# A change to a kernel

A Trainium2 kernel in raw Bass. Each change is traced through the code before it is run; then its result is given, and at the end why.

## The inputs

From the reference program:

~~~python
D_MODEL = 1024
BATCH = 1
SEQ = 1024
DEPTH = 1
ATTN_HEADS = 8
ATTN_HEAD_DIM = 64
ATTN_V_DIM = 2 * ATTN_HEAD_DIM
ROPE_THETA = 500000.0
ROPE_DIM = ATTN_HEAD_DIM // 4
Q_BLOCK = 128
GMLP_WIDTH = D_MODEL
GMLP_GROUPS = 8
GMLP_GROUP_DIM = GMLP_WIDTH // GMLP_GROUPS
GMLP_CHUNK = 128
PEER_HEADS = 8
PEER_KEYS = 128
PEER_EXPERTS = PEER_KEYS * PEER_KEYS
PEER_TOPK = 16
PEER_QDIM = 256
PEER_HALF = PEER_QDIM // 2
PEER_TOKEN_BLOCK = 128
NORM_EPS = 1e-6
N_MOD = 6
Q_COLS = ATTN_HEADS * 2 * ATTN_HEAD_DIM
K_COLS = ATTN_HEADS * 2 * ATTN_HEAD_DIM
V_COLS = ATTN_HEADS * ATTN_V_DIM
Z_COLS = 2 * GMLP_WIDTH
GATE_COLS = 2 * D_MODEL
IN_COLS = Q_COLS + K_COLS + V_COLS + Z_COLS + GATE_COLS
SPLITS = [Q_COLS, Q_COLS + K_COLS, Q_COLS + K_COLS + V_COLS, Q_COLS + K_COLS + V_COLS + Z_COLS]
kernel_name = "hybrid_diffattn_gmlp_peer_encoder"
~~~

The reference program's inputs, by name, type and shape:

~~~text
x: float32 [1, 1024, 1024]
c: float32 [1, 1024]
positions: int32 [1, 1024]
w_ada: float32 [1, 1024, 6144]
b_ada: float32 [1, 6144]
g_pre_mix: float32 [1, 1024]
g_post_mix: float32 [1, 1024]
w_in: float32 [1, 1024, 7168]
lambda_q1: float32 [1, 64]
lambda_k1: float32 [1, 64]
lambda_q2: float32 [1, 64]
lambda_k2: float32 [1, 64]
g_subln: float32 [1, 128]
w_attn_branch: float32 [1, 1024, 1024]
gmlp_ln_g: float32 [1, 1024]
gmlp_ln_b: float32 [1, 1024]
w_spatial: float32 [1, 8, 128, 128]
b_spatial: float32 [1, 8, 128]
w_gmlp_branch: float32 [1, 1024, 1024]
w_out: float32 [1, 1024, 1024]
g_pre_ffn: float32 [1, 1024]
g_post_ffn: float32 [1, 1024]
w_peer_q: float32 [1, 1024, 2048]
peer_sub_keys: float32 [1, 8, 2, 128, 128]
peer_u: float32 [1, 16384, 1024]
peer_v: float32 [1, 16384, 1024]
~~~

## The kernel

This version passes the check below. Parts that the changes do not touch are left out, as marked.

~~~python
import math
from contextlib import ExitStack
import numpy as np
import concourse.bass as bass
from concourse import mybir
F32 = mybir.dt.float32
F32R = mybir.dt.float32r
F16 = mybir.dt.float16
I32 = mybir.dt.int32
U32 = mybir.dt.uint32
ALU = mybir.AluOpType
ACT = mybir.ActivationFunctionType
AXX = mybir.AxisListType.X
P = 128
T = 1024
D = 1024
KT = D // P
TB = T // P
HALF = 512
# ... lines 20 to 23 left out
KEYS = 128
# ... lines 25 to 32 left out
ND = 4
NG = TB - ND
EARLY_DOTS = 144
Q0, K0, V0, ZU0, ZV0, GA0, GG0 = 0, 8, 16, 24, 32, 40, 48
class Layer:
# ... lines 38 to 53 left out
    def build(self):
        nc = self.nc
        with self.ctx:
# ... lines 57 to 72 left out
            self.route_scr = self.scratch("route_scratch", [KEYS, P, HALF])
            self.h2_scr = self.scratch("token_rows_scratch", [NG, P, D])
# ... lines 75 to 115 left out
    def conditioning(self, x):
# ... lines 117 to 129 left out
        with ExitStack() as s:
# ... lines 131 to 141 left out
            with nc.Block() as block:
# ... lines 143 to 169 left out
                def _(dve):
# ... lines 171 to 187 left out
                    link(dve.tensor_scalar(turns[:], turns[:], magic, None, ALU.subtract))
# ... lines 189 to 191 left out
                    for part in (c1, c2, c3):
                        link(dve.scalar_tensor_tensor(ang[:], turns[:], -part, ang[:], ALU.mult, ALU.add))
# ... lines 194 to 214 left out
                    link(dve.tensor_tensor(self.lam[:], lam2[:, 2:3], lam2[:, 3:4], ALU.subtract))
                    link(dve.tensor_scalar(self.lam[:], self.lam[:], LAMBDA_INIT, None, ALU.add))
    def broadcast_rows(self, pe, to, diag):
        for half in range(2):
            last = pe.matmul(to[half], self.ones_head[:], diag[:, half * HALF:(half + 1) * HALF], start=True, stop=True)
        return last
    def mean_square(self, name, src, rstd, sq, total=None, summed_before=False):
# ... lines 222 to 232 left out
        with ExitStack() as c:
# ... lines 234 to 237 left out
            with nc.Block() as block:
                @block.scalar
                def _(act):
# ... lines 241 to 248 left out
                    act.activation(rstd[:], ps[:, 2:4].rearrange("p b t -> p (b t)"), ACT.Copy).then_inc(copied, 1)
# ... lines 250 to 285 left out
    def rms_modulate(self, name, x, gain, shift, hi, lo, summed_before=False):
# ... lines 287 to 291 left out
        with ExitStack() as s:
# ... lines 293 to 295 left out
            with nc.Block() as block:
                @block.vector
                def _(dve):
# ... lines 299 to 303 left out
                    for k in range(KT):
# ... lines 305 to 307 left out
                        dve.tensor_tensor(lo[:, k], sq[:, k % 2], hi[:, k].bitcast(F32), ALU.subtract).then_inc(lo_done, 1)
                @block.scalar
                def _(act):
                    for k in range(KT):
# ... lines 312 to 314 left out
                        act.activation(hi[:, k], sq[:, k % 2], ACT.Copy).then_inc(hi_done, 1)
    def product3(self, pe, out, w_hi, w_lo, x_hi, x_lo, start, stop):
        pe.matmul(out, w_hi, x_hi, start=start, stop=False)
        pe.matmul(out, w_hi, x_lo, start=False, stop=False)
        return pe.matmul(out, w_lo, x_hi, start=False, stop=stop)
    def projection(self, name, wt, first, x_hi, x_lo, tiles, act_out=None, dve_out=None, pe_after=None, dve_after=None, pool_program=None,
                   segments=None, rows=None):
# ... lines 322 to 330 left out
        with ExitStack() as c:
# ... lines 332 to 335 left out
            per_tile, row_base = rows or (0, 0)
            if rows:
# ... lines 338 to 346 left out
            with nc.Block() as block:
                @block.sync
                def _(sp):
# ... lines 350 to 363 left out
                    if rows:
# ... lines 365 to 367 left out
                def _(act):
                    def split(j, s):
                        act.wait_ge(loaded[s], j * 8 + (16 - 8 * s))
                        act.wait_ge(product, j + 1)
                        act.activation(flat(w_hi, s), raw[:, s], ACT.Copy).then_inc(w_hi_done, 1)
                    def empty(j, s, own):
                        for i in range(per_tile):
# ... lines 375 to 377 left out
                            act.activation(r_out[:, slot], r_ps[slot], ACT.Copy).then_inc(r_copied, 1)
# ... lines 379 to 383 left out
                    for s in range(2):
                        split(s, s)
                    for begin, end, own, _ in segments:
                        with act.Fori(begin // 2, min(end // 2, turns - 1)) as it:
                            for s in range(2):
                                empty(it * 2 + s, s, own)
                                split(it * 2 + (2 + s), s)
# ... lines 391 to 393 left out
                def _(dve):
                    dve.sem_inc(w_split, 2)
                    def split(j, s):
                        dve.wait_ge(w_hi_done, j + 1)
                        dve.tensor_tensor(flat(w_lo, s), raw[:, s], flat(w_hi, s).bitcast(F32), ALU.subtract).then_inc(w_split, 1)
# ... lines 399 to 402 left out
                    for s in range(2):
                        split(s, s)
                    if dve_after is None:
                        for begin, end, _, own in segments:
                            with dve.Fori(begin // 2, min(end // 2, turns - 1)) as it:
                                for s in range(2):
                                    empty(it * 2 + s, s, own)
                                    split(it * 2 + (2 + s), s)
                        for s in range(2):
                            empty(tiles - 2 + s, s, own)
                    else:
                        empty(0, 0, dve_out)
                        split(2, 0)
                        with dve.Fori(0, turns - 2) as it:
                            for s in range(2):
                                empty(it * 2 + (1 + s), 1 - s, dve_out)
                                split(it * 2 + (3 + s), 1 - s)
                                dve_after(dve, it * 2 + s, s)
                        empty(tiles - 3, 1, dve_out)
                        split(tiles - 1, 1)
# ... lines 423 to 429 left out
                def _(pe):
                    pe.sem_inc(product, 2)
                    pe.sem_inc(emptied, 2)
                    if rows:
# ... lines 434 to 437 left out
                    def tile(j, s):
# ... lines 439 to 441 left out
                        for half in range(2):
                            t = slice(half * HALF, (half + 1) * HALF)
                            for k in range(KT):
                                if half * KT + k in rows_at:
                                    turn_rows(j, s, rows_at.index(half * KT + k))
                                last = self.product3(pe, self.psum[:, 2 * s + half], w_hi[:, s, k], w_lo[:, s, k],
# ... lines 448 to 473 left out
    def attention(self, h_hi, h_lo):
# ... lines 475 to 480 left out
        KK, QQ, VV = range(3)
# ... lines 482 to 504 left out
        with ExitStack() as c:
# ... lines 506 to 514 left out
            plain = self.sb(c, "att_plain", [P, 2, HALF])
            swung = self.sb(c, "att_swung", [P, HALF])
            prob = self.sb(c, "att_prob", [P, 2, T])
            amap = self.sb(c, "att_map", [P, 2, T])
            a_hi = self.sb(c, "att_a_hi_t", [P, KT, HALF], F32R)
            a_lo = self.sb(c, "att_a_lo_t", [P, KT, HALF], F32R)
# ... lines 521 to 523 left out
            o = self.sb(c, "att_o", [P, HALF])
            flat = lambda t, s: t[:, s].rearrange("p k n -> p (k n)")
            cols = lambda half: slice(half * HALF, (half + 1) * HALF)
# ... lines 527 to 546 left out
            SPLITS = {0: (QQ, 0), 2: (VV, 0), 4: (KK, 1)}
            with nc.Block() as block:
# ... lines 549 to 558 left out
                def _(act):
                    def split_weights(g, i):
# ... lines 561 to 563 left out
                        act.activation(flat(w_hi, r), raw[:], ACT.Copy).then_inc(w_hi_done, 1)
                    def copy(g, e):
                        act.wait_ge(projected, g.at(6, e + 5))
                        act.wait_ge(x_split, g.at(6, e + 5))
                        act.activation(plain[:, e % 2], job, ACT.Copy).then_inc(copied, 1)
                    def high(g, e):
                        i, half = HALVES[e]
                        if i == VV:
                            act.wait_ge(prepared, g.at(6, e + 1))
                            act.activation(v_hi[:, g.par, cols(half)], job, ACT.Copy).then_inc(x_hi_done, 1)
                        else:
                            act.wait_ge(rope, g.at(12, 3 * e + 3))
                            for m in range(2):
                                own = map_rows[m]
                                if i == KK:
                                    last = act.activation(k_both[own, g.par, m, cols(half)], plain[own, e % 2], ACT.Copy)
                                else:
                                    for rows in map_rows:
                                        last = act.activation(q_twice[rows, g.par, m, cols(half)], plain[own, e % 2], ACT.Copy)
# ... lines 583 to 589 left out
                    def turned_hi(h, b):
# ... lines 591 to 593 left out
                        act.activation(a_hi[:, :, (b % 4) * P:(b % 4 + 1) * P], turned.rearrange("p (k q) -> p k q", q=P),
                                       ACT.Copy).then_inc(a_hi_done, 1)
                    def out(h, half):
                        act.wait_ge(out_summed, h.at(2, half + 2))
                        act.wait_ge(stored[1 - half], h.at(16, 16 + 16 * half))
                        act.activation(o[:], o_acc, ACT.Copy).then_inc(out_copied, 1)
                        act.wait_ge(out_copied, h.at(2, half + 2))
                        act.dma_start(self.o_scr[bass.ds(h.at(1, 0), 1), :, cols(half)].rearrange("o p n -> (o p) n"),
                                      o[:]).then_inc(stored[half], 16)
                    def body(h, g):
                        for b in range(BPH):
# ... lines 605 to 612 left out
                            if g and b in SPLITS:
                                i, after = SPLITS[b]
# ... lines 615 to 638 left out
                def _(dve):
# ... lines 640 to 643 left out
                    def split_weights(g, i):
                        r = g.ring(i)
                        dve.wait_ge(w_hi_done, g.at(3, i + 1))
                        dve.tensor_tensor(flat(w_lo, r), raw[:], flat(w_hi, r).bitcast(F32), ALU.subtract).then_inc(w_split, 1)
                    def swing(g, e):
                        i, half = HALVES[e]
                        dve.wait_ge(prepared, g.at(6, e + 1))
                        dve.scalar_tensor_tensor(swung[:], job, SCALE if i == QQ else 1.0, self.sin[:, cols(half)],
                                                 ALU.mult, ALU.mult).then_inc(rope, 1)
                    def rope_sum(g, e):
                        i, half = HALVES[e]
                        x = plain[:, e % 2]
                        dve.scalar_tensor_tensor(x, x, SCALE if i == QQ else 1.0, self.cos[:, cols(half)],
# ... lines 657 to 659 left out
                    def low(g, e):
                        i, half = HALVES[e]
                        dve.wait_ge(x_hi_done, g.at(6, e + 1))
                        if i == VV:
                            last = dve.tensor_tensor(v_lo[:, g.par, cols(half)], job, v_hi[:, g.par, cols(half)].bitcast(F32), ALU.subtract)
                        else:
                            for m in range(2):
                                own = map_rows[m]
                                high = (k_both if i == KK else q_twice)[own, g.par, m, cols(half)].bitcast(F32)
                                to = k_both[map_rows[1 - m], g.par, m, cols(half)] if i == KK else q_lo[own, g.par, cols(half)]
                                last = dve.tensor_tensor(to, plain[own, e % 2], high, ALU.subtract)
# ... lines 671 to 676 left out
                    def combine(h, b):
# ... lines 678 to 685 left out
                        dve.scalar_tensor_tensor(amap[:, b % 2], prob[:, 0], zr[:, 0:1], prob[:, 1], ALU.mult, ALU.subtract)\
                           .then_inc(mixed, 1)
                    def turned_lo(h, b):
                        dve.wait_ge(a_hi_done, h.at(BPH, b + 1))
                        q = slice((b % 4) * P, (b % 4 + 1) * P)
                        dve.tensor_tensor(a_lo[:, :, q], turned.rearrange("p (k q) -> p k q", q=P),
                                          a_hi[:, :, q].bitcast(F32), ALU.subtract).then_inc(a_split, 1)
                    def body(h, g):
                        for b in range(BPH):
# ... lines 695 to 708 left out
                            if g and b in SPLITS:
                                i, after = SPLITS[b]
# ... lines 711 to 731 left out
                def _(pe):
# ... lines 733 to 739 left out
                    def project(g, e):
# ... lines 741 to 747 left out
                        for k in range(KT):
                            last = self.product3(pe, job, w_hi[:, r, k], w_lo[:, r, k], h_hi[:, k, cols(half)], h_lo[:, k, cols(half)],
# ... lines 750 to 760 left out
                    def scores(h, b):
# ... lines 762 to 764 left out
                        for m in range(2):
                            own = map_rows[m]
                            pe.wait_ge(exped, h.at(2 * BPH, 2 * b + m + 1))
                            for half in range(2):
                                to = ps[:, 2 * m + half]
                                pe.matmul(to, q_twice[:, h.par, m, q], k_both[:, h.par, m, cols(half)], start=True, stop=False)
                                last = pe.matmul(to, q_lo[own, h.par, q], k_both[own, h.par, m, cols(half)], start=False, stop=True)
# ... lines 772 to 778 left out
                    def times_v(h, half):
# ... lines 780 to 782 left out
                        for k in range(TB):
                            v = slice(k * P, (k + 1) * P)
                            last = self.product3(pe, o_acc, v_hi[:, h.par, v], v_lo[:, h.par, v],
# ... lines 786 to 812 left out
    def gmlp_and_gates(self, h_hi, h_lo):
# ... lines 814 to 825 left out
        with ExitStack() as c:
# ... lines 827 to 830 left out
            with ExitStack() as p:
# ... lines 832 to 881 left out
                self.projection("front", a["w_in"], ZU0, h_hi, h_lo, TILES, pool_program=pool_program, rows=(3, 0), segments=[
# ... lines 883 to 893 left out
            with nc.Block() as block:
                @block.tensor
                def _(pe):
                    for half in range(2):
                        last = pe.matmul(ps[:, half], self.ones_mean[:], total[:, half * HALF:(half + 1) * HALF], start=True, stop=True)
                    last.then_inc(mean_done, 1)
                @block.vector
                def _(dve):
                    dve.wait_ge(mean_done, 1)
                    for k in range(KT):
                        dve.tensor_tensor(zv[:, k], zv[:, k], ps[:, 0:2].rearrange("p b t -> p (b t)"), ALU.subtract).then_inc(centred, 1)
# ... lines 905 to 916 left out
    def spatial(self, zv, rstd, w, bias, tables):
# ... lines 918 to 936 left out
        with ExitStack() as c:
# ... lines 938 to 944 left out
            with nc.Block() as block:
# ... lines 946 to 967 left out
                def _(act):
                    act.wait_ge(tables, 32)
                    act.activation(w_hi[:], w[:], ACT.Copy).then_inc(w_hi_done, 1)
# ... lines 971 to 973 left out
                    def high(j, s):
                        act.wait_ge(v_turned, j + 1)
                        act.wait_ge(mixed, j + 1)
                        act.activation(v_hi[:, s], turned[s], ACT.Copy).then_inc(v_hi_done, 1)
# ... lines 978 to 986 left out
                def _(dve):
# ... lines 988 to 990 left out
                    dve.tensor_tensor(w_lo[:], w[:], w_hi[:].bitcast(F32), ALU.subtract).then_inc(w_split, 1)
                    def norm(j, s):
                        dve.tensor_tensor(v[:, s], zv[:, bass.ds(j, 1)].rearrange("p o t -> p (o t)"), rstd[:], ALU.mult).then_inc(normed, 1)
                    def low(j, s):
                        dve.wait_ge(v_hi_done, j + 1)
                        dve.tensor_tensor(v_lo[:, s], turned[s], v_hi[:, s].bitcast(F32), ALU.subtract).then_inc(v_split, 1)
# ... lines 997 to 1014 left out
                def _(pe):
# ... lines 1016 to 1024 left out
                    def mix(j, s):
                        pe.wait_ge(v_split, j + 1)
                        pe.wait_ge(biased, j + 1)
                        for k in range(TB):
                            cols = slice(k * P, (k + 1) * P)
                            wh = w_hi[:, bass.ds(j, 1)].rearrange("q o p -> q (o p)")
                            wl = w_lo[:, bass.ds(j, 1)].rearrange("q o p -> q (o p)")
                            pe.matmul(sv[s][:, cols], v_hi[:, s, cols], wh, start=True, stop=False)
                            pe.matmul(sv[s][:, cols], v_hi[:, s, cols], wl, start=False, stop=False)
                            last = pe.matmul(sv[s][:, cols], v_lo[:, s, cols], wh, start=False, stop=True)
# ... lines 1035 to 1051 left out
    def head_norm(self, o, hi, lo):
# ... lines 1053 to 1064 left out
        with ExitStack() as c:
            sq = self.sb(c, "head_sq", [P, 2, T])
            token = self.sb(c, "head_token", [P, HEADS * TB])
            with nc.Block() as block:
# ... lines 1069 to 1073 left out
                def _(act):
# ... lines 1075 to 1081 left out
                    for h in range(HEADS):
                        act.wait_ge(normed, h + 1)
                        act.activation(hi[:, h], o[:, h], ACT.Copy).then_inc(hi_done, 1)
# ... lines 1085 to 1095 left out
                def _(dve):
# ... lines 1097 to 1107 left out
                    for h in range(HEADS):
# ... lines 1109 to 1115 left out
                        dve.tensor_tensor(lo[:, h], o[:, h], hi[:, h].bitcast(F32), ALU.subtract).then_inc(lo_done, 1)
# ... lines 1117 to 1125 left out
    def attention_branch(self, wide, x_hi, x_lo, sg_hi, sg_lo):
# ... lines 1127 to 1132 left out
        with ExitStack() as c:
            gate = self.sb(c, "attn_gate", [P, 2, T])
            raw = self.sb(c, "attn_sg_raw", [P, 2, T])
            def act_out(act, j, s, acc, emptied):
                act.wait_ge(sg_loaded[s], j * 8 + (16 - 8 * s))
                act.activation(column(sg_hi, j), raw[:, s], ACT.Copy).then_inc(sg_hi_done, 1)
            def dve_out(dve, j, s, acc, emptied):
# ... lines 1140 to 1142 left out
                dve.tensor_tensor(column(sg_lo, j), raw[:, s], column(sg_hi, j).bitcast(F32), ALU.subtract).then_inc(sg_split, 1)
# ... lines 1144 to 1153 left out
    def spatial_branch(self, wide, x_hi, x_lo, m_hi, m_lo):
# ... lines 1155 to 1159 left out
        with ExitStack() as c:
            gate = self.sb(c, "spat_gate", [P, 2, T])
            term = self.sb(c, "spat_term", [P, 2, T])
            def act_out(act, j, s, acc, emptied):
                act.wait_ge(added, j + 1)
                act.activation(column(m_hi, j), column(wide, j), ACT.Copy).then_inc(m_hi_done, 1)
            def dve_out(dve, j, s, acc, emptied):
# ... lines 1167 to 1171 left out
                dve.tensor_tensor(column(m_lo, j), column(wide, j), column(m_hi, j).bitcast(F32), ALU.subtract).then_inc(m_split, 1)
            self.projection("spat", self.a["w_gmlp"], 0, x_hi, x_lo, KT, act_out=act_out, dve_out=dve_out,
                            pool_program=self.load_gates(gate, KT, g_loaded))
    def out_projection(self, wide, m_hi, m_lo, total):
        squared = self.sem("out_squared")
        summed = self.sem("out_summed")
        with ExitStack() as c:
            sq = self.sb(c, "out_sq", [P, 2, T])
            def act_out(act, j, s, acc, emptied):
                act.wait_ge(summed, j + 1)
                act.activation(sq[:, s], acc, ACT.Square).then_inc(squared, 1)
                act.activation(wide[:, bass.ds(j, 1)].rearrange("p o t -> p (o t)"), acc, ACT.Copy).then_inc(emptied, 1)
# ... lines 1184 to 1192 left out
            self.projection("out", self.a["w_out"], 0, m_hi, m_lo, KT, act_out=act_out, dve_out=dve_out, rows=(4, 3 * 4 * KT))
# ... lines 1194 to 1245 left out
    def route(self, h2_hi, h2_lo, lists):
        with ExitStack() as c:
            vals = self.sb(c, "top_vals", [P, TB, SIDES, TOPK])
            idxs = self.sb(c, "top_idxs", [P, TB, SIDES, TOPK], F16)
            self.side_tops(h2_hi, h2_lo, vals, idxs)
            self.stage_end()
            self.token_rows(h2_hi, h2_lo)
            self.stage_end()
            self.up_and_lists(vals, idxs, h2_hi, h2_lo, *lists)
            self.stage_end()
    def token_rows(self, h2_hi, h2_lo):
# ... lines 1257 to 1260 left out
        with ExitStack() as c:
            rows = self.sb(c, "h2_rows", [P, 2, D])
            to = [ps[:, 2 * s:2 * s + 2].rearrange("p b t -> p (b t)") for s in range(2)]
            with nc.Block() as block:
                @block.tensor
                def _(pe):
                    for g in range(NG):
                        if g >= 2:
                            pe.wait_ge(copied, g - 1)
                        tok = slice((ND + g) * P, (ND + g + 1) * P)
                        for k in range(KT):
                            at = to[g % 2][:, k * P:(k + 1) * P]
                            pe.matmul(at, h2_hi[:, k, tok].bitcast(F32), self.ident[:], start=True, stop=False)
                            last = pe.matmul(at, h2_lo[:, k, tok].bitcast(F32), self.ident[:], start=False, stop=True)
                        last.then_inc(turned, 1)
                @block.scalar
                def _(act):
                    for g in range(NG):
# ... lines 1279 to 1281 left out
                        act.activation(rows[:, g % 2], to[g % 2], ACT.Copy).then_inc(copied, 1)
                        act.wait_ge(copied, g + 1)
                        act.dma_start(self.h2_scr[g], rows[:, g % 2]).then_inc(stored[g % 2], 16)
                    for s in range(2):
                        act.wait_ge(stored[s], 16 * (NG // 2))
    def side_tops(self, h2_hi, h2_lo, vals, idxs):
# ... lines 1288 to 1297 left out
        with ExitStack() as c:
# ... lines 1299 to 1301 left out
            with nc.Block() as block:
# ... lines 1303 to 1306 left out
                def _(act):
                    act.wait_ge(keys_loaded, 16)
                    act.activation(k_hi[:], k_raw[:], ACT.Copy).then_inc(keys_hi_done, 1)
                @block.vector
                def _(dve):
                    dve.wait_ge(keys_hi_done, 1)
                    dve.tensor_tensor(k_lo[:], k_raw[:], k_hi[:].bitcast(F32), ALU.subtract).then_inc(keys_split, 1)
# ... lines 1314 to 1319 left out
            def act_out(act, j, s, acc, emptied):
                act.wait_ge(scored, j + 1)
                act.activation(q_hi[:, s], acc, ACT.Copy).then_inc(q_hi_done, 1)
            def dve_out(dve, j, s, acc, emptied):
                dve.wait_ge(q_hi_done, j + 1)
                dve.tensor_tensor(q_lo[:, s], acc, q_hi[:, s].bitcast(F32), ALU.subtract).then_inc(emptied, 1)
# ... lines 1326 to 1368 left out
            self.projection("rq", a["w_peer"], 0, h2_hi, h2_lo, SIDES, act_out=act_out, dve_out=dve_out,
                            pe_after=pe_after, dve_after=top)
    def up_and_lists(self, vals, idxs, h2_hi, h2_lo, expert_at, expert_of, weight_of, dots):
        nc, a, ps = self.nc, self.a, self.psum
        SEL = HEADS * TOPK
        GROUP, QUAD = 8, 4
        PIECES = 8
        GROUPS = P // GROUP
        QUADS = P // QUAD
        PER_BLOCK = 20
        AHEAD = 6
        UNITS = KT * (PER_BLOCK - AHEAD) // GROUPS
        C = KEYS
        LATE = ND * PER_BLOCK
# ... lines 1383 to 1388 left out
        onehots = self.sem("sc_onehots")
# ... lines 1390 to 1396 left out
        u_hi_done = self.sem("sc_u_hi")
        u_split = self.sem("sc_u_split")
        hidden = self.sem("sc_hidden")
        gelu_done = self.sem("sc_gelu")
        h_stored = [self.sem(f"sc_h_stored{s}") for s in range(2)]
        hid = [ps[:, s] for s in range(2)]
        U_RING = 4
        TAIL = C - LATE
        PER_CHUNK = EARLY_DOTS // TAIL
        EXP_AT, CHOSEN_AT, TURN_AT, LIST_AT = 4, 9, 11, 14
# ... lines 1407 to 1414 stand in the diff
            best = self.sb(c, "sc_best", [P, HEADS, TOPK])
            pos = self.sb(c, "sc_pos", [P, HEADS, TOPK], U32)
            pos_i = self.sb(c, "sc_pos_i", [P, 2, SEL], U32)
            pos_h = self.sb(c, "sc_pos_h", [P, 2, SEL], F16)
            norm = self.sb(c, "sc_norm", [P, 2, HEADS])
            picks = self.sb(c, "sc_picks", [P, 3, SEL])
            scaled = self.sb(c, "sc_scaled", [SEL, P])
            key_pair = self.sb(c, "sc_key_pair", [SEL, 2, P])
            weight_h = self.sb(c, "sc_weight_h", [SEL, P], F16)
            parts = self.sb(c, "sc_weight_parts", [SEL, 2, P])
# ... lines 1425 to 1431 left out
            u_raw = self.sb(c, "sc_u_raw", [P, 2, D])
            gelu = self.sb(c, "sc_gelu_t", [P, 2, HALF])
            rows = [w[:].rearrange("k s g n -> k (s g n)").bitcast(F32) for w in (away, second)]
            flat_cand = (cand[:].rearrange("p h a b -> p (h a b)"), cand2[:].rearrange("p h c -> p (h c)"))
            u_rows = [flat_cand[r // 2][:, r % 2 * D:(r % 2 + 1) * D] for r in range(U_RING)]
            with nc.Block() as block:
                @block.sync
                def _(sp):
                    dst = self.route_scr.rearrange("i j (b t) -> b j i t", t=P)
                    def load(j):
                        if j >= C:
                            return
                        if j >= 2:
                            sp.wait_ge(u_split, j - 1)
                        sp.dma_start(u_raw[:, j % 2], a["peer_uT"][j]).then_inc(u_loaded[j % 2], 16)
# ... lines 1447 to 1465 stand in the diff
                        sp.wait_ge(h_stored[s], 16 * (C // 2))
                @block.gpsimd
                def _(pool):
                    pool.iota(iota16[:], [[1, TOPK]], base=0, channel_multiplier=0, allow_small_or_imprecise_dtypes=True).then_inc(iotas, 1)
                    pool.iota(key_of[:], [[1, KEYS]], base=0, channel_multiplier=0, allow_small_or_imprecise_dtypes=True).then_inc(iotas, 1)
                    every_u = self.u_rows.rearrange("i j d -> (i j) d")
                    def fetch_u(n):
                        r = n % U_RING
                        if n >= U_RING:
                            pool.wait_ge(dotted, n - U_RING + 1)
# ... lines 1476 to 1489 stand in the diff
                    def do(ins):
                        n[0] += 1
                        ins.then_inc(chain, 1)
                    def all_so_far():
                        if n[0]:
                            dve.wait_ge(chain, n[0])
                    def routing(n, part):
                        b = n // 2 if n % 2 == 0 else ND + n // 2
                        g = b - ND
# ... lines 1499 to 1518 left out
                        if part == 0:
# ... lines 1520 to 1523 left out
                        elif part == 1:
                            for h in range(HEADS):
                                do(dve.match_replace(cand2[:, h], best[:, h, 0:8], cflat[h], LOWEST))
                        elif part == 2:
                            for h in range(HEADS):
                                do(dve.max_index(pos[:, h, 0:8], best[:, h, 0:8], cflat[h]))
                        elif part == 3:
# ... lines 1531 to 1535 left out
                            dve.tensor_tensor(weight, best[:], best[:, :, 0:1].to_broadcast([P, HEADS, TOPK]), ALU.subtract).then_inc(exp_in, 1)
                        elif part == 4:
                            for h in range(HEADS):
                                do(dve.max_index(pos[:, h, 8:16], best[:, h, 8:16], cand2[:, h]))
                        elif part == 5:
# ... lines 1541 to 1547 left out
                        elif part == 6:
                            picked(0)
                        elif part == 7:
                            matches(1)
                        elif part == 8:
                            picked(1)
                        elif part == 9:
# ... lines 1555 to 1566 left out
                        elif part == 10:
                            dve.wait_ge(chosen, n + 1)
                            do(dve.tensor_copy(expert_at[:, g], picks[:, 0]))
                        elif part == LIST_AT:
                            dve.wait_ge(turned, n + 1)
                            dve.tensor_copy(expert_of[:, g], ps[:, 2 + g % 2, 0:P]).then_inc(listed, 1)
                    def tables(b):
# ... lines 1574 to 1580 left out
                        do(dve.tensor_tensor(parts[:, 1], scaled[:], weight_h[:], ALU.subtract))
                        all_so_far()
                        dve.wait_ge(keys_ready, b + 1)
                        for q in range(GROUPS):
                            s = q % 2
                            if b or q >= 2:
                                dve.wait_ge(onehots, b * GROUPS + q - 1)
# ... lines 1588 to 1593 left out
                            dve.wait_ge(distances, b * GROUPS + q + 1)
                            dve.tensor_scalar(second[:, s].rearrange("k g n -> k (g n)"), away[:, s].rearrange("k g n -> k (g n)"),
                                              0.0, None, ALU.is_equal).then_inc(onehots, 1)
                            routing(2 * b + 1, q)
                        dve.wait_ge(onehots, (b + 1) * GROUPS)
                    def dot(n):
                        r, g = n % U_RING, n // P
                        if n % P == 0:
                            dve.wait_ge(rows_loaded[g], 16)
                        dve.wait_ge(u_got[r], 16 * (n // U_RING + 1))
                        dve.tensor_tensor_reduce(out=u_rows[r], in0=u_rows[r], in1=rows[g], scale=1.0, scalar=0.0,
                                                 op0=ALU.mult, op1=ALU.add, accum_out=dots[:, g, n % P:n % P + 1]).then_inc(dotted, 1)
                    dve.wait_ge(iotas, 2)
                    for b in range(ND):
                        for part in range(CHOSEN_AT + 1):
                            routing(2 * b, part)
                        tables(b)
                    dve.wait_ge(listed, NG)
                    for n in range(EARLY_DOTS):
                        dot(n)
                    dve.wait_ge(dotted, EARLY_DOTS)
                @block.scalar
                def _(act):
# ... lines 1617 to 1623 stand in the diff
                        if j >= 2:
                            act.wait_ge(h_stored[s], 16 * (j // 2))
# ... lines 1626 to 1635 stand in the diff
                        act.activation(weight, weight, ACT.Exp).then_inc(exp_out, 1)
                    def apart(b, q):
                        s = q % 2
                        if b or q >= 2:
                            act.wait_ge(onehots, b * GROUPS + q - 1)
                        for i in range(GROUP):
                            t = q * GROUP + i
                            last = act.activation(away[:, s, i], key_of[:], ACT.Abs, bias=key_pair[:, 1, t:t + 1], scale=-1.0)
                        last.then_inc(distances, 1)
                    for b in range(ND):
                        j = b * PER_BLOCK
# ... lines 1647 to 1654 left out
                        if b:
                            act.wait_ge(stored, 16 * PIECES * b)
                        made = AHEAD
                        for q in range(GROUPS):
                            for quad in (2 * q, 2 * q + 1):
                                act.wait_ge(matrices, b * QUADS + quad + 1)
                                act.activation(stage[:, :, quad * QUAD:(quad + 1) * QUAD].rearrange("j i t -> j t i"),
                                               ps[:, 4 + quad % 4].rearrange("j (t i) -> j t i", i=KEYS), ACT.Copy).then_inc(staged, 1)
                            if q + 2 < GROUPS:
                                apart(b, q + 2)
                            if q == EXP_AT:
                                exponentials(2 * b + 1)
                            if UNITS * (q + 1) >= KT * (made + 1 - AHEAD):
                                chunk(j + made)
                                made += 1
                        assert made == PER_BLOCK
                    for j in range(LATE, C):
                        chunk(j)
# ... lines 1673 to 1685 stand in the diff
                    for b in range(ND):
                        for i in range(AHEAD):
                            for k in range(KT):
                                piece(b * PER_BLOCK + i, k)
                        pe.wait_ge(chosen, 2 * b + 1)
                        if b:
                            pe.wait_ge(staged, b * QUADS)
                        for i in range(3):
                            last = pe.transpose(ps[:, 4, i * P:(i + 1) * P], picks[:, i], self.ident[:])
                        last.then_inc(turned, 1)
                        for q in range(GROUPS):
                            for unit in range(UNITS * q, UNITS * (q + 1)):
                                piece(b * PER_BLOCK + AHEAD + unit // KT, unit % KT)
                            pe.wait_ge(onehots, b * GROUPS + q + 1)
# ... lines 1700 to 1717 left out
                    for j in range(LATE, C):
                        for k in range(KT):
                            piece(j, k)
    def experts(self, y, expert_at, expert_of, weight_of, dots):
        nc, a, ps = self.nc, self.a, self.psum
        C = KEYS
        SEG = C // NG
        DOTS = P // SEG
        DOT_CHUNKS = (NG * P - EARLY_DOTS) // DOTS
# ... lines 1727 to 1731 left out
        rows_loaded = [self.sem(f"ex_rows_loaded{i}") for i in range(2)]
# ... lines 1733 to 1751 left out
        with ExitStack() as c:
# ... lines 1753 to 1755 left out
            g = self.sb(c, "g", [P, 2, HALF])
            h = self.sb(c, "h", [P, 2, HALF])
            act_hi = self.sb(c, "act_hi", [P, 4, HALF], F32R)
            act_lo = self.sb(c, "act_lo", [P, 4, HALF], F32R)
            rows = self.sb(c, "ex_rows", [P, 2, D])
# ... lines 1761 to 1769 left out
            with nc.Block() as block:
                @block.sync
                def _(sp):
                    for g2 in range(1, 3):
                        sp.dma_start(rows[:, g2 % 2], self.h2_scr[g2]).then_inc(rows_loaded[g2 % 2], 16)
                    for j in range(C):
                        s = j % 2
                        if j == SEG:
                            sp.wait_ge(dotted, 2 * P - EARLY_DOTS)
                            sp.dma_start(rows[:, 1], self.h2_scr[3]).then_inc(rows_loaded[1], 16)
# ... lines 1780 to 1787 left out
                def _(pool):
                    every_v = a["peer_v"].rearrange("i j d -> (i j) d")
                    every_u = self.u_rows.rearrange("i j d -> (i j) d")
                    def fetch_u(n):
                        r, i = n % U_RING, n - EARLY_DOTS
                        if i >= U_RING:
                            pool.wait_ge(dotted, i - U_RING + 1)
                        pool.indirect_dma_start(u_rows[:, r], None, every_u,
                                                bass.IndirectOffsetOnAxis(ap=expert_at[:, n // P, n % P:n % P + 1], axis=0)).then_inc(u_got[r], 16)
# ... lines 1797 to 1804 left out
                    for j in range(C):
                        if j < DOT_CHUNKS:
                            for i in range(DOTS):
                                fetch_u(EARLY_DOTS + j * DOTS + i)
                        fetch_v(j)
                @block.scalar
                def _(act):
                    def parts(j):
# ... lines 1813 to 1816 left out
                        act.activation(act_hi[:, ring], g[:, s], ACT.Copy).then_inc(a_hi_done, 1)
                        act.wait_ge(v_loaded[s], 16 * (j // 2 + 1))
                        act.activation(v_hi[:, ring], v_raw[:, s], ACT.Copy).then_inc(v_hi_done, 1)
                    def row_out(b):
                        act.wait_ge(mixed, 32 * (b + 1))
                        act.activation(row[:], row_ps, ACT.Copy).then_inc(row_copied, 1)
                    def place_row(b):
                        act.wait_ge(row_turned, b + 1)
                        tok = slice(HALF + b * P, HALF + (b + 1) * P)
                        act.activation(y[:, :, tok], turn_ps.rearrange("p (k t) -> p k t", t=P), ACT.Copy).then_inc(row_placed, 1)
                    def gates_curve(b):
                        if b:
                            act.wait_ge(dotted, P * (b + 1) - EARLY_DOTS)
                        act.activation(curve[:], dots[:, b % 2], ACT.Gelu_apprx_tanh).then_inc(curved, 1)
                    def gates_in(b):
# ... lines 1832 to 1835 left out
                        act.activation(spread[:, on:on + 32 * P].rearrange("p (t w) -> p t w", w=32)[:, :, 0:1].rearrange("p t w -> p (t w)"),
                                       gate_t, ACT.Copy).then_inc(spaced, 1)
                        if b:
                            place_row(b - 1)
                    for j in range(C):
# ... lines 1841 to 1848 left out
                def _(dve):
                    dve.memset(spread[:], 0.0).then_inc(zeroed, 1)
                    def dot(n):
                        r, b, i = n % U_RING, n // P, n - EARLY_DOTS
                        if i == 0 or n % P == 0:
                            dve.wait_ge(rows_loaded[b % 2], 16 * (b // 3 + 1))
                        dve.wait_ge(u_got[r], 16 * (i // U_RING + 1))
                        dve.tensor_tensor_reduce(out=u_rows[:, r], in0=u_rows[:, r], in1=rows[:, b % 2], scale=1.0, scalar=0.0,
                                                 op0=ALU.mult, op1=ALU.add, accum_out=dots[:, b % 2, n % P:n % P + 1]).then_inc(dotted, 1)
                    def add(pair, tiles):
                        for n in tiles:
                            to = y[:, n, 0:HALF]
# ... lines 1861 to 1865 left out
                    for j in range(C):
# ... lines 1867 to 1869 left out
                        if j == 0:
                            dve.memset(y[:, :, 0:HALF], 0.0).then_inc(zeroed, 1)
# ... lines 1872 to 1875 left out
                        next_dots = range(EARLY_DOTS + j * DOTS, EARLY_DOTS + (j + 1) * DOTS) if j < DOT_CHUNKS else range(0)
# ... lines 1877 to 1883 left out
                        dve.tensor_tensor(act_lo[:, ring], g[:, s], act_hi[:, ring].bitcast(F32), ALU.subtract).then_inc(a_split, 1)
# ... lines 1885 to 1887 left out
                        dve.tensor_tensor(v_lo[:, ring], v_raw[:, s], v_hi[:, ring].bitcast(F32), ALU.subtract).then_inc(v_split, 1)
# ... lines 1889 to 1898 left out
                    add(C // 2 - 1, range(KT))
                @block.tensor
                def _(pe):
# ... lines 1902 to 1912 left out
                    def mix(m, half):
# ... lines 1914 to 1920 left out
                        for lane in range(LANES):
                            t = lane * 32 + at
                            first = 32 * t + on - at
                            last = pe.matmul(ps[lane * 32:(lane + 1) * 32, 4 + half], spread[:, first:first + 32],
                                             v_rows[:, r * LANES + lane, half * HALF:(half + 1) * HALF], start=at == 0, stop=at == 31)
                        if half == 1:
                            last.then_inc(mixed, 1)
                    for pair in range(C // 2):
# ... lines 1929 to 1933 left out
                        for n in range(KT):
# ... lines 1935 to 1937 left out
                            for i in range(2):
                                ring = (2 * pair + i) % 4
                                last = self.product3(pe, ps[:, n % 4], v_hi[:, ring, d], v_lo[:, ring, d], act_hi[:, ring], act_lo[:, ring],
# ... lines 1941 to 1996 left out
~~~

## The check

Each version is built for the chip and then run in the instruction-level simulator with its race detector on. The run must end, and the outputs must be finite and agree with the reference within bounds. A version can fail by a data race, a semaphore race, a deadlock, NaN or inf, wrong values, a read of memory that it has not written, or a refusal by the build. The simulator fills memory that was never written with NaN and refuses most reads of bytes that still belong to an earlier tile. The race detector takes semaphore waits and drains, with what follows from them, as order. Queue order serves between TensorE's matmuls and transposes, except in the row-tile case below; on another engine it does not order a compute instruction's write after an earlier compute instruction's read, whatever the distance. It also counts as data races, when nothing orders them, two engines on one PSUM bank and 32-partition quadrant, reads included; two matmuls from different row tiles of one tiling mode into one bank and quadrant; and two Pool instructions in which different Q7 cores both read or both write the same 16 partitions, the cores being counted from each operand's start partition. A wait on an engine's compute instruction covers its earlier compute instructions. Most reads of SBUF or PSUM bytes last written under another tensor's name are refused, padding included.

## Change 1, to the kernel above

~~~diff
--- before.py
+++ after.py
@@ -1407,8 +1407,9 @@
         rows_loaded = [self.sem(f"sc_rows_loaded{s}") for s in range(2)]
         u_got = [self.sem(f"sc_u_got{r}") for r in range(U_RING)]
         dotted = self.sem("sc_dotted")
-        u_hi = [h2_hi[:, 2 * s:2 * s + 2, HALF:T] for s in range(2)]
-        u_lo = [h2_lo[:, 2 * s:2 * s + 2, HALF:T] for s in range(2)]
+        SPLITS = 4
+        u_hi = [h2_hi[:, 2 * r:2 * r + 2, HALF:T] for r in range(SPLITS)]
+        u_lo = [h2_lo[:, 2 * r:2 * r + 2, HALF:T] for r in range(SPLITS)]
         with ExitStack() as c:
             cand = self.sb(c, "sc_cand", [P, HEADS, TOPK, TOPK])
             cand2 = self.sb(c, "sc_cand2", [P, HEADS, TOPK * TOPK])
@@ -1447,19 +1448,23 @@
                     def store(b, piece):
                         k = slice(piece * KEYS // PIECES, (piece + 1) * KEYS // PIECES)
                         sp.dma_start(dst[b, :, k], stage[:, k]).then_inc(stored, 16)
-                    load(0)
-                    load(1)
+                    FIRST = 2 + SPLITS
+                    for j in range(FIRST):
+                        load(j)
                     for b in range(ND + 1):
+                        if b == ND:
+                            sp.wait_ge(onehots, ND * GROUPS)
+                            sp.dma_start(rows[0], self.h2_scr[0]).then_inc(rows_loaded[0], 16)
                         if b:
                             sp.wait_ge(staged, QUADS * b)
                         if b == ND:
-                            for g in range(2):
-                                sp.dma_start(rows[g], self.h2_scr[g]).then_inc(rows_loaded[g], 16)
+                            sp.dma_start(rows[1], self.h2_scr[1]).then_inc(rows_loaded[1], 16)
                         for i in range(PER_BLOCK):
-                            if b and i < PIECES:
-                                store(b - 1, i)
-                            load(b * PER_BLOCK + 2 + i)
-                    for j in range((ND + 1) * PER_BLOCK + 2, C):
+                            if b and i < PIECES // 2:
+                                store(b - 1, 2 * i)
+                                store(b - 1, 2 * i + 1)
+                            load(b * PER_BLOCK + FIRST + i)
+                    for j in range((ND + 1) * PER_BLOCK + FIRST, C):
                         load(j)
                     sp.wait_ge(stored, 16 * PIECES * ND)
                     for s in range(2):
@@ -1476,14 +1481,14 @@
                         pool.indirect_dma_start(u_rows[r], None, every_u,
                                                 bass.IndirectOffsetOnAxis(ap=expert_at[:, n // P, n % P:n % P + 1], axis=0)).then_inc(u_got[r], 16)
                     for j in range(C):
-                        s = j % 2
+                        s, r = j % 2, j % SPLITS
+                        pool.wait_ge(u_hi_done, j + 1)
+                        pool.tensor_tensor(u_lo[r], u_raw[:, s].rearrange("p (h n) -> p h n", h=2), u_hi[r].bitcast(F32), ALU.subtract).then_inc(u_split, 1)
                         if j >= LATE:
                             if j == LATE:
                                 pool.wait_ge(listed, NG)
                             for i in range(PER_CHUNK):
                                 fetch_u((j - LATE) * PER_CHUNK + i)
-                        pool.wait_ge(u_hi_done, j + 1)
-                        pool.tensor_tensor(u_lo[s], u_raw[:, s].rearrange("p (h n) -> p h n", h=2), u_hi[s].bitcast(F32), ALU.subtract).then_inc(u_split, 1)
                 @block.vector
                 def _(dve):
                     n = [0]
@@ -1617,7 +1622,7 @@
                     def split(j):
                         s = j % 2
                         act.wait_ge(u_loaded[s], 16 * (j // 2 + 1))
-                        act.activation(u_hi[s], u_raw[:, s].rearrange("p (h n) -> p h n", h=2), ACT.Copy).then_inc(u_hi_done, 1)
+                        act.activation(u_hi[j % SPLITS], u_raw[:, s].rearrange("p (h n) -> p h n", h=2), ACT.Copy).then_inc(u_hi_done, 1)
                     def chunk(j):
                         s = j % 2
                         act.wait_ge(hidden, j + 1)
@@ -1626,10 +1631,10 @@
                         act.activation(gelu[:, s], hid[s], ACT.Gelu_apprx_tanh).then_inc(gelu_done, 1)
                         act.wait_ge(gelu_done, j + 1)
                         act.dma_start(self.h_scr[j], gelu[:, s]).then_inc(h_stored[s], 16)
-                        if j + 2 < C:
-                            split(j + 2)
-                    split(0)
-                    split(1)
+                        if j + SPLITS < C:
+                            split(j + SPLITS)
+                    for j in range(SPLITS):
+                        split(j)
                     weight = picks[:, 2]
                     def exponentials(n):
                         act.wait_ge(exp_in, n + 1)
@@ -1673,13 +1678,13 @@
                 @block.tensor
                 def _(pe):
                     def piece(j, k):
-                        s = j % 2
+                        s, r = j % 2, j % SPLITS
                         if k == 0:
                             pe.wait_ge(u_split, j + 1)
                             if j >= 2:
                                 pe.wait_ge(gelu_done, j - 1)
                         part, cols = k // 4, slice((k % 4) * P, (k % 4 + 1) * P)
-                        last = self.product3(pe, hid[s], u_hi[s][:, part, cols], u_lo[s][:, part, cols], h2_hi[:, k, 0:HALF], h2_lo[:, k, 0:HALF],
+                        last = self.product3(pe, hid[s], u_hi[r][:, part, cols], u_lo[r][:, part, cols], h2_hi[:, k, 0:HALF], h2_lo[:, k, 0:HALF],
                                              k == 0, k == KT - 1)
                         if k == KT - 1:
                             last.then_inc(hidden, 1)
~~~

### Trace

1. The diff, hunk by hunk.
 - Slots: `u_hi` and `u_lo` go from two views to four (`SPLITS = 4`), `h2_hi[:, 2r:2r+2, HALF:T]` and the same of `h2_lo`, so k tiles 4..7 of the second token half are newly used.
 - Sync queue: six loads up front (`FIRST = 6`) instead of two. At `b == ND` the DMA into `rows[0]` (the bytes of `away`) waits on `onehots` 64, and the one into `rows[1]` (`second`) on `staged`. Stores go two per trip over four trips. Loads run at `b * PER_BLOCK + FIRST + i`.
 - Pool: slot `r = j % 4`; the subtraction of chunk j moves ahead of the `listed` wait and the `fetch_u` calls of chunk j.
 - Scalar: `split(j)` writes `u_hi[j % 4]`; four splits up front; `chunk(j)` ends with `split(j + 4)`.
 - Tensor: `piece` reads `u_hi[r]`, `u_lo[r]`; `hid[s]` stays at two banks.

2. Are the new bytes, k tiles 4..7 at HALF:T, still needed? The last printed reader is `token_rows`, `h2_hi[:, k, tok]` with tok in the second half, and `self.stage_end()` follows it before `up_and_lists`. Inside the stage PE reads of h2 only `h2_hi[:, k, 0:HALF]` and `h2_lo[:, k, 0:HALF]` besides the slots, and `experts` does not receive h2. Each slot has shape [P, 2, 512], matching `u_raw[:, s]` seen as "p (h n)" with h=2. The operands stay SBUF ones on Pool and Scalar. Closed on the printed lines.

3. Can a slot be overwritten while read? `split(4)` writes `u_hi[0]` at the end of `chunk(0)`, after `act.wait_ge(hidden, 1)`. `hidden` 1 comes from PE's last product on chunk 0, and PE had waited on `u_split` 1, so Pool's read of `u_hi[0]` is covered too. Pool's write of `u_lo[0]` for chunk 4 waits on `u_hi_done` 5, which follows that. In the middle, chunk 40 and chunk 44 share slot 0 with `hidden` 41 between. The last, `split(127)`, comes at the end of `chunk(123)` since 123 + 4 < 128. Closed by the `hidden` wait.

4. Does `u_raw` still hold with two buffers? `load(j)` executes `sp.wait_ge(u_split, j - 1)`, so load 2 needs chunk 0 split by Pool, which itself waited on the scalar high part. `u_loaded[0]` thus gets its second 16 only after the first 16 arrived and was waited on. Start-up: load 0, load 1, split 0, Pool 0 gives `u_split` 1, load 2, split 2, and so on to load 5 with `u_split` 4. The four opening splits need loads 0..3 only. No cycle there.

5. Do the stores of block 0 still meet the scalar wait `stored` 128 at b=1? The sync queue at b=1 issues stores 0,1, load 26 (`u_split` 25), stores 2,3, load 27, stores 4,5, load 28 (`u_split` 27), stores 6,7. Chunk 26's split comes from the end of `chunk(22)`. The lines 1647 to 1654 that would place chunks 20..25 before the wait are left out, but `made = AHEAD` after the wait says six chunks of the block are already made. So `u_split` can reach 30 and 27 suffices. Closed, with that reading of the missing lines.

6. Is the early overwrite of `away` ordered? `onehots` 64 comes from the vector instruction that reads `away` after waiting on `distances` 64, the scalar engine's last `apart(3, 15)`. That covers the printed writers and reader. Vector lines 1588 to 1593 precede the same increment. What PE reads in 1700 to 1717 is left out, so no more is claimed on `away`. `rows[1]` waits on `staged` 128 as before.

7. When does the sync queue reach that DMA? Block b=3 runs `load(60 + 6 + i)` for i 0..19, that is loads 66 to 85, all before the `b == ND` trip. The last ones wait as follows:
 - load 82: `u_split` 81, Pool's subtraction of chunk 80;
 - load 83: `u_split` 82, chunk 81;
 - load 84: `u_split` 83, chunk 82;
 - load 85: `u_split` 84, chunk 83.
 Before the change the last load of b=3 was 60 + 2 + 19 = 81, needing `u_split` 80, chunk 79, which lies before `LATE` = 4 * 20 = 80.

8. Can Pool reach the subtraction of chunk 82 by itself? `TAIL` = 128 - 80 = 48 and `PER_CHUNK` = 144 // 48 = 3. Pool's program:
 - j=80: subtraction (`u_split` 81), wait `listed` 4, fetch n = 0, 1, 2;
 - j=81: subtraction (`u_split` 82), fetch n = 3, then n = 4 with `pool.wait_ge(dotted, n - U_RING + 1)`, which is `dotted` 1;
 - j=82: subtraction, only after that wait.
 So `u_split` 83 requires `dotted` >= 1.

9. Who raises `dotted`? In this stage only `dot(n)` on the vector engine. `dot(0)` first executes `dve.wait_ge(rows_loaded[0], 16)`, since n % P == 0. The only increment of `rows_loaded[0]` here is the sync DMA `sp.dma_start(rows[0], self.h2_scr[0])` in the b=4 trip.
 That trip comes behind load 84 (b=3, i=18) in the same program.
 The cycle: load 84 waits on `u_split` 83; Pool's chunk 82 waits behind `dotted` 1; `dot(0)` waits on `rows_loaded[0]` 16; that DMA stands behind load 84.

10. Does the moved subtraction in Pool, or some slack, break it? The move gives one more split before the fetches of the same chunk: without it `u_split` would stop at 81, with it at 82. Load 84 needs 83, so it is one short, and load 85 two short. The ring admits only n = 0..3 without a dot. Neither the four slots nor the scalar engine helps, because only Pool increments `u_split` and no other printed path raises `rows_loaded[0]`. The `onehots` wait is placed after the loads of b=3, so it does not bring the DMA forward of load 84.

11. Does anything fail before this point? `tables(3)` can complete: chunks up to 79 end with `split(83)`, whose load 83 needs `u_split` 82, available after Pool's j=81 subtraction. That subtraction is reached once `listed` is 4, at part 14 of n=7. At q=14 `made` is 18 and 7 * 15 = 105 reaches 8 * 13 = 104, so `chunk(78)` runs and needs `split(82)` with load 82, needing `u_split` 81, which Pool gives before its `listed` wait. No stop and no race appears earlier.

12. Weighing: slot reuse, `u_raw` reuse, the paired stores and the early `away` overwrite close on waits. The four-way cycle of step 9 has no timing in it and is met on every schedule, at load 84 of the sync queue. The forecast is a deadlock.

Verdict before the run: it deadlocks (chance of passing: 3 in 100).

### Result

The version deadlocked.

~~~text
DeadlockException: Deadlock detected!
simulate(): machine quiescent with 6 timeline(s) still parked — deadlock:
  Core 0: PL waits for DVE, DVE waits for SP, SP waits for PL.
  The program has branches, so an instruction said to be still to come may never run.
  Core 0: PL is stuck at I-9102 (RegisterMove, just before kernel.py:1481): sc_dotted (Sem127) is 0 and must be >= 1. DVE I-30917 (ISA, kernel.py:1609) would add 1, but comes 2 instructions after I-11711, where DVE is stuck; 143 more instructions would add to it.
  Core 0: DVE is stuck at I-11711 (EventSemaphore, just before kernel.py:1609): sc_rows_loaded0 (Sem121) is 0 and must be >= 16. SP I-8821 (DMACopy, kernel.py:1457) would add 16, but comes 2 instructions after I-8817, where SP is stuck.
  Core 0: SP is stuck at I-8817 (DMACopy, kernel.py:1447): sc_u_split (Sem116) is 82 and must be >= 83. PL I-9109 (TensorTensor, kernel.py:1486) would add 1, but comes 4 instructions after I-9102, where PL is stuck; 45 more instructions would add to it.
  Core 0: ACT is stuck at I-13428 (Activation, kernel.py:1625): sc_u_loaded0 (Sem113) is 672 and must be >= 688. SP I-8817 (DMACopy, kernel.py:1447) would add 16, but SP is stuck at it; 21 more instructions would add to it.
  Core 0: PE is stuck at I-17140 (EventSemaphore, just before kernel.py:317): sc_u_split (Sem116) is 82 and must be >= 83. PL I-9109 (TensorTensor, kernel.py:1486) would add 1, but comes 4 instructions after I-9102, where PL is stuck; 45 more instructions would add to it.
~~~

## Trying a fix

Step 9 of the trace found this cycle. SP I-8817 is load 84, waiting for `sc_u_split` 83 at 82; PL I-9102 waits for `sc_dotted` 1, DVE I-11711 for `sc_rows_loaded0` 16. A repair must issue the `rows[0]` DMA before load 84, yet after load 83, the last one that block 3 needs.

~~~diff
--- before.py
+++ after.py
@@ -1453,7 +1453,4 @@
                         load(j)
                     for b in range(ND + 1):
-                        if b == ND:
-                            sp.wait_ge(onehots, ND * GROUPS)
-                            sp.dma_start(rows[0], self.h2_scr[0]).then_inc(rows_loaded[0], 16)
                         if b:
                             sp.wait_ge(staged, QUADS * b)
@@ -1464,4 +1461,7 @@
                                 store(b - 1, 2 * i)
                                 store(b - 1, 2 * i + 1)
+                            if b * PER_BLOCK + i == LATE - 2:
+                                sp.wait_ge(onehots, ND * GROUPS)
+                                sp.dma_start(rows[0], self.h2_scr[0]).then_inc(rows_loaded[0], 16)
                             load(b * PER_BLOCK + FIRST + i)
                     for j in range((ND + 1) * PER_BLOCK + FIRST, C):
~~~

The DMA now goes out once, at b=3, i=18. `onehots` 64 needs nothing past `split(83)`, so load 83 suffices and `dot(0)` can run. Pool's chunk 83 needs only `dotted` 5, which lets load 85 and then the `rows[1]` DMA through, long before `dot(128)`. Counts and space stay as they were. The remaining risk is a reader of `away` in the left-out tensor lines, or a later fault that the stop hid. Chance of passing: 88 in 100.

The patched version passed the check.

The run confirms the cure; no chip ran the patched version. Putting the `onehots` 64 wait before loads 84 and 85 gives up no prefetch: load 84 needs `u_split` 83 and so a dot, and the vector engine reaches `dot(0)` only after its own wait for `onehots` 64. The rest of the change stays. Two readings in the cause are too strong. "must issue" is one way only: Pool's subtractions could also be freed from the fetches. And "after load 83" is sufficient, not shown necessary: `distances` 64 is posted before `chunk(77)`, and the other conditions of `onehots` 64 stand partly in left-out lines.

## Why change 1 failed

The rule: a DMA that an engine's progress depends on may not stand behind a load that needs that same progress. In the passing kernel block 3 ended with load 81, which needs chunk 79's subtraction, before `LATE` = 80 and so before any fetch. A chip would hang as well (not run): each engine runs its own instruction stream, and the Trainium skill's page "Debugging Trainium Hangs" names unsatisfiable semaphore waits as a cause.

The trace in hindsight. The forecast was right, and steps 7 to 9 decided it. Recounted: `u_split` stops at 82; with the old Pool order it would stop at 81; `made` is 18 at q = 14, so `chunk(78)` runs there. The printed `sc_u_loaded0` of 672 is 42 even loads, 0 to 82. The run getting that far settles the start-up and `stored` doubts of steps 4 and 5. Step 5 rested on left-out lines, as did part of step 6; step 2 spoke of printed readers only. The patched version keeps the four slots and the `onehots` wait before the overwrite of `away`, and it passed.

To carry over. When a queue is made to prefetch further ahead, recount the last prefetch issued before each other DMA on that queue. Check that the engine freeing its buffer can post that count before it first waits on anything that DMA feeds.
